# A change to a kernel

A Trainium2 kernel in raw Bass. Each change is traced through the code before it is run; then its result is given, and at the end why.

## The inputs

From the reference program:

~~~python
D_MODEL = 1024
BATCH = 1
SEQ = 256
DEPTH = 2
HEAD_DIM = 64
MOBA_HEADS = 8
MOBA_BLOCK = 256
MOBA_TOPK = 3
SB_HEADS = 8
MLA_HEADS = 8
MLA_Q_LORA = 256
MLA_KV_LORA = 128
MLA_NOPE = 64
MLA_ROPE = 32
MLA_V = 64
MLA_QK = MLA_NOPE + MLA_ROPE
ROPE_THETA = 500000.0
PARTIAL_ROT = HEAD_DIM // 4
Q_BLOCK = 128
D_FF = 2816
N_BRANCH = 3
BRANCH_W = 512
N_SUB = 3
EPS = 1e-6
MOBA_W = MOBA_HEADS * HEAD_DIM
SB_W = SB_HEADS * HEAD_DIM
SPLIT_1 = 3 * MOBA_W
SPLIT_2 = SPLIT_1 + 3 * SB_W
SPLIT_3 = SPLIT_2 + MLA_Q_LORA
SPLIT_4 = SPLIT_3 + MLA_KV_LORA
SPLIT_5 = SPLIT_4 + MLA_ROPE
N_IN = SPLIT_5 + N_BRANCH * D_MODEL
ROPE_THETA_2 = 10000.0
NORM_EPS = 1e-6
BIG = 1e9
NSA_HEADS = 8
NSA_KV_GROUPS = 2
NSA_HEADS_PER_GROUP = NSA_HEADS // NSA_KV_GROUPS
CMP_BLOCK = 32
CMP_STRIDE = 16
CMP_HIDDEN = 256
SLC_BLOCK = 64
SLC_TOPK = 16
WINDOW = 512
NSA_WIDTH = NSA_HEADS * HEAD_DIM
NSA_KV_WIDTH = NSA_KV_GROUPS * HEAD_DIM
DIFF_HEADS = 4
DIFF_QK_WIDTH = DIFF_HEADS * 2 * HEAD_DIM
def setup_inputs(seed=0):
    out = dict(first_inputs(seed))
    for name, value in second_inputs(seed + 1).items():
        if name != "x":
            out[name + "_2"] = value
    return out
def setup_inputs(seed=0):
    import zlib
    import numpy as np
    out = dict(_drawn_inputs(seed))
    spreads = {}
    factors = {'mla_q_norm': 4.281,
     'cmp_pos_k_2': 25.289,
     'cmp_k_w2_2': 2.675,
     'cmp_pos_v_2': 5.178,
     'diff_lq1_2': 4.712,
     'diff_lk1_2': 8.0,
     'diff_lq2_2': 3.483,
     'diff_lk2_2': 8.0,
     'diff_subln_2': 4.208,
     'sgu_norm_2': 8.0,
     'b_merge_2': 8.0,
     'sgu_b_2': 3.443,
     'ffn_norm_2': 2.92}
    for name, (base, spread) in spreads.items():
        noise = np.random.default_rng([zlib.crc32(name.encode()), seed]).standard_normal(out[name].shape)
        drawn = base * np.exp(spread * noise) if base else spread * noise
        out[name] = __import__('jax').numpy.asarray(drawn.astype(out[name].dtype))
    for name, factor in factors.items():
        out[name] = (out[name] * factor).astype(out[name].dtype)
    return out
~~~

## The kernel

This version passes the check below. Parts that the changes do not touch are left out, as marked.

~~~python
import math
from collections import Counter
from contextlib import ExitStack, contextmanager
import numpy as np
import concourse.bass as bass
from concourse import mybir
F32 = mybir.dt.float32
F32R = mybir.dt.float32r
I32 = mybir.dt.int32
ALU = mybir.AluOpType
ACT = mybir.ActivationFunctionType
AX = mybir.AxisListType
P = 128
S = 256
D = 1024
KD = D // P
DEPTH = 2
# ... lines 18 to 21 left out
TW = 2048
RING = 3
# ... lines 24 to 27 left out
C_CMP, N_CMP = 32, (S - 32) // 16 + 1
G = 2
# ... lines 30 to 35 left out
ADA_PER_SUB = 24
ADA_UNITS = DEPTH * 3 * ADA_PER_SUB
CONSTS = {}
# ... lines 39 to 43 left out
N_CONST = _at
N_MATRICES = CONSTS["invf"][0]
# ... lines 46 to 65 left out
N_LOADS = 2
# ... lines 67 to 98 left out
    "tile_used": 75, "ug_ready": 1, "vq_ready": 1, "vr_ready": 1, "vs_ready": 1, "vsum_ready": 1, "wt_ready":
# ... lines 100 to 106 left out
            "raw_full2": 2, "sil_ready": 2, "tile_used": 6}
# ... lines 108 to 111 left out
        self.eng, self.sems, self.n, self.loops = eng, sems, Counter(), []
# ... lines 113 to 118 left out
    def counts(self, name):
        self.n[name] += 1
        return self.sems[name], UNIT.get(name, 1)
    def next(self, name, k=1):
        self.n[name] += k
        return self.sems[name], self.value(name, self.n[name])
    def nth(self, name, n):
        assert n >= 1, (name, n)
        return self.sems[name], self.value(name, n)
    @contextmanager
    def layer(self, per):
        before = Counter(self.n)
# ... lines 131 to 136 left out
        before = Counter(self.n)
# ... lines 138 to 146 left out
def build(nc, w, ada, xin, cin, posin, const_in, block1_in, par1_in, block2_in, norms2_in, final_in, out):
    ctx = ExitStack()
    with ctx:
        def sb(name, shape, dt=F32):
            return ctx.enter_context(nc.sbuf_tensor(name, [P] + list(shape), dt))
        raw = sb("raw", [RING, TW])
        whi = sb("whi", [RING, TW], F32R)
# ... lines 154 to 156 left out
        hhi, hlo = hx[:, 0, :, :], hx[:, 1, :, :]
# ... lines 158 to 161 left out
        ff = sb("ff", [4, S])
        adat = sb("adat", [2, D])
        cact = sb("cact", [D])
        merged = sb("merged", [KD, S])
        set_a = sb("set_a", [20, S])
        set_b = sb("set_b", [12, S])
# ... lines 168 to 172 left out
        tables2 = sb("tables2", [2, S])
        const = sb("const", [N_CONST])
        blk = sb("blk", [max(N_BLOCK1, N_BLOCK2)])
# ... lines 176 to 178 left out
        x_sums = sb("x_sums", [2, 2])
        part = sb("part", [4])
        r_res = sb("r_res", [2])
        r_x = sb("r_x", [2])
        modc = sb("modc", [3, 24])
        modf = sb("modf", [3, 24])
# ... lines 185 to 193 left out
        gate_b = sb("gate_b", [24])
        idle = sb("idle", [384], F32R)
        spare = sb("spare", [1])
        ps = ctx.enter_context(nc.psum_tensor("ps", [P, 8, 512], F32))
        def c(name, rows=P):
            a, b = CONSTS[name]
            return const[0:rows, a:b]
# ... lines 201 to 206 left out
        def p1(layer, name, i=0, n=None):
            a, b = (layer * N_PAR1 + at for at in PAR1[name])
            return par1_all[:, a + i:a + i + n] if n else par1_all[:, a:b]
        sq = set_a[:, 0:8, :]
        res = set_a[:, 0:8, :].rearrange("p (t c) s -> p t (c s)", t=2)
        unit_x = set_a[:, 8:16, :].rearrange("p (t c) s -> p t (c s)", t=2)
        g_row = set_b[:, 4:8, :].rearrange("p c s -> p (c s)")
# ... lines 214 to 219 stand in the diff
        ident = c("ident")
        stat = ps[:, 6, :].rearrange("p (c s) -> p c s", c=2)
        names = ["raw_full0", "raw_full1", "raw_full2", "hi_ready", "lo_ready", "tile_used",
# ... lines 223 to 237 left out
        sems = {n: ctx.enter_context(nc.semaphore(n)) for n in names}
        s_load = ctx.enter_context(nc.semaphore("s_load"))
# ... lines 240 to 245 stand in the diff
        s_blk1 = ctx.enter_context(nc.semaphore("s_blk1"))
        s_blk2 = ctx.enter_context(nc.semaphore("s_blk2"))
        s_fnorm = ctx.enter_context(nc.semaphore("s_fnorm"))
        s_final = ctx.enter_context(nc.semaphore("s_final"))
        s_out = ctx.enter_context(nc.semaphore("s_out"))
# ... lines 251 to 271 left out
        pos_in = bufC[:, 0, 0:S].bitcast(I32)
# ... lines 273 to 304 left out
        early = adat[:, :, :].rearrange("p a (c s) -> p (a c) s", s=S)
        late = cact[:, :].rearrange("p (c s) -> p c s", s=S)
# ... lines 307 to 318 stand in the diff
                self.q, self.k, self.units, self.scale = q, k, units, scale
                self.turns, self.values, self.pair_units = turns, values, pair_units
# ... lines 321 to 333 left out
        diff = Instance(q_sb, k_sb, 8, HD ** -0.5, 4, lambda u, kb: vb[:, kb, 128 * u:128 * u + 128], 1,
                        lambda u: (0, 128), False, fused=True)
# ... lines 336 to 350 stand in the diff
                    .then_inc(sems[f"raw_full{j}"], 16)
            def load_ffn(first):
                with sp.Fori(0, NJ) as turn:
                    for j in range(RING):
                        sp.wait_ge(sems["lo_ready"], first + turn * RING + j + 1)
                        load(first + turn * RING + (RING + j), j)
            def load_mixer(first, tiles, beside):
                for k in range(tiles):
                    sp.wait_ge(sems["lo_ready"], first + k + 1)
                    load(first + (k + RING), k % RING)
                    beside(k)
            def exchange(dst, src, heads, half, ready):
                for head in heads:
                    for a, b in ((head, head + half), (head + half, head)):
                        sp.dma_start(dst[a:a + half], src[b:b + half]).then_inc(sems[ready], 16)
            def taken(n):
                sp.wait_ge(*T.nth("pj_out", T.n["pj_out"] + n))
# ... lines 368 to 406 left out
            at = DEPTH * B1_TILES + (DEPTH - 1) * B2_TILES
# ... lines 408 to 410 left out
                    sp.wait_ge(sems["lo_ready"], turn * RING + (at + MIX2_TILES + j + 1))
                    load(turn * RING + (at + MIX2_TILES + RING + j), j)
            for i in (0, 1, 3):
                t, at = i // 2, slice(i % 2 * 512, i % 2 * 512 + 512)
# ... lines 415 to 418 left out
        def _(pe):
# ... lines 420 to 422 left out
            fresh_h = [False]
            value_banks = [None, None]
            def blocks(out_ap, pairs, start=True, stop=True, skip=False):
                last = None
                for i, (sh, sl, mh, ml) in enumerate(pairs):
                    first, end = i == 0, i == len(pairs) - 1
# ... lines 429 to 455 left out
                last.then_inc(*T.counts("tile_used"))
# ... lines 457 to 490 left out
                chunk(bank, slot, 1).then_inc(*T.counts("tile_used"))
# ... lines 492 to 503 left out
            def values_lower():
# ... lines 505 to 508 left out
                last.then_inc(*T.counts("tile_used"))
            def values_upper():
                slot = tile()
                for t in range(2):
                    value_rows(slot, value_banks[t], t, 1).then_inc(*T.counts("tile_used" if t else "part_ready"))
            def project(kind):
# ... lines 515 to 518 left out
                bank = open_fill()
                last = features(bank, slot) if kind == "features" else tokens(bank, slot)
                last.then_inc(*T.counts("tile_used"))
# ... lines 522 to 534 stand in the diff
            def gate_row(i):
                pe.wait_ge(*T.next("gcol_ready"))
                for m in range(KD):
# ... lines 538 to 540 left out
            def wait_h(n):
                pe.wait_ge(*T.next("h_ready", n))
# ... lines 543 to 558 left out
            def turn(ins, u):
# ... lines 560 to 565 left out
                src = bufB[:, 0 if ins.fused else u % 2, :]
# ... lines 567 to 582 left out
            def weigh(ins, u, ready, before=lambda u: None):
# ... lines 584 to 586 left out
                units = (u, u + 1)
                o = [ps[a:b, 3, 0:S] for a, b in (ins.rows(i) for i in units)]
                first = ins.pair_units == 2 or u % 4 == 0
                for i in range(2):
                    emit = before(units[i])
                    if emit:
                        emit(o[i])
                        first = False
# ... lines 595 to 672 left out
                last.then_inc(*T.counts("tile_used"))
# ... lines 674 to 687 left out
                    rows(slot, 0, c_, 1).then_inc(*T.counts("tile_used"))
# ... lines 689 to 696 left out
                    rows(slot, 1, c_, 1).then_inc(*T.counts("tile_used"))
# ... lines 698 to 700 left out
            def wide(bank, slot, k, i, first):
                mm(ps[:, bank + i, :].rearrange("p (a s) -> p a s", a=2),
                   whi[:, slot, k * 256 + i * P:k * 256 + (i + 1) * P], hx[:, :, k, :], start=first, stop=False)
            def narrow(bank, slot, k, i, end):
                return mm(ps[:, bank + i, 0:S], wlo[:, slot, k * 256 + i * P:k * 256 + (i + 1) * P], hhi[:, k, :],
                          start=False, stop=end)
            def features_fresh(bank):
                slot = tile()
                for k in range(KD):
                    pe.wait_ge(*T.next("h_ready"))
# ... lines 711 to 715 left out
            def features_wide(bank):
                slot = T.n["lo_ready"] % RING
                pe.wait_ge(*T.nth("hi_ready", T.n["lo_ready"] + 1))
# ... lines 719 to 721 left out
                pe.wait_ge(*T.next("lo_ready"))
# ... lines 723 to 726 left out
            def gate_up():
                n = T.n["g_chunks"]
                T.n["g_chunks"] += 1
                for bank, summed in ((4, "ga_ready"), (6, "ua_ready")):
# ... lines 731 to 736 stand in the diff
                if gate is not None:
                    gate_row(gate)
                for c_, t in ((0, 0), (1, 0), (0, 1), (1, 1)):
                        last = blocks(ps[:, 2 * t + c_, :],
                                      [(yhi[:, parity, cc, t * P:(t + 1) * P], ylo[:, parity, cc, t * P:(t + 1) * P],
                                        whi[:, slot, cc * D + c_ * 512:cc * D + (c_ + 1) * 512],
                                        wlo[:, slot, cc * D + c_ * 512:cc * D + (c_ + 1) * 512]) for cc in range(2)],
                                      start=first, stop=end, skip=True)
# ... lines 745 to 752 stand in the diff
                    for parity in (1, 0):
                        gate_up()
                        down(parity)
                gate_up()
                down(1)
                down(0, end=True, gate=gate)
                if not more:
                    return
                keep_busy(28, 7)
                turn_rows()
# ... lines 763 to 775 stand in the diff
                    for i in range(4):
                        project("features")
# ... lines 778 to 792 left out
                    features(open_fill(), slot, width=128, chunks=1).then_inc(*T.counts("tile_used"))
# ... lines 794 to 804 left out
                                .then_inc(*T.counts("tile_used"))
# ... lines 806 to 827 left out
                                last.then_inc(*T.counts("tile_used" if i == 3 else "part_ready"))
# ... lines 829 to 845 left out
                                last.then_inc(*T.counts("tile_used" if t == 1 else "part_ready"))
# ... lines 847 to 888 left out
                        tokens(open_fill(), slot).then_inc(*T.counts("tile_used"))
                    slot = tile()
                    features(open_fill(), slot, width=128, chunks=1).then_inc(*T.counts("tile_used"))
# ... lines 892 to 909 left out
                            last.then_inc(*T.counts("tile_used"))
# ... lines 911 to 1027 left out
        def _(act):
            T = Tally(act, sems)
            A = nc.scalar.activation
            def split_high():
                k = T.n["hi_ready"]
                slot = k % RING
                act.wait_ge(*T.next(f"raw_full{slot}"))
                if k - (RING - 1) >= 1:
                    act.wait_ge(*T.nth("tile_used", k - (RING - 1)))
                A(whi[:, slot, :], raw[:, slot, :], ACT.Copy).then_inc(*T.counts("hi_ready"))
            def split_ahead():
                if T.n["hi_ready"] < T.n["tile_used"] + RING:
                    split_high()
            def tile_done(wait=True):
                split_ahead()
                if wait:
                    act.wait_ge(*T.next("tile_used"))
                else:
                    T.n["tile_used"] += 1
# ... lines 1047 to 1056 left out
                act.wait_ge(*T.nth("tile_used", T.n["tile_used"]))
# ... lines 1058 to 1073 left out
            def side(c_):
                return slice(512 * c_, 512 * c_ + 512)
            def add_square(src, t, c_, sums):
                return A(res[:, t, side(c_)], src, ACT.Square, accum_out=sums[:, t, c_:c_ + 1])
            def first_half(sums, t, col):
                act.drain()
                A(part[:, col:col + 1], sums[:, t, 0:1], ACT.Identity, bias=c("eps"), scale=1.0 / D)
            def row_root(sums, t, col, dst, ready, after=None):
                act.drain()
                if after:
                    act.wait_ge(*T.next(after))
                A(part[:, col:col + 1], sums[:, t, 1:2], ACT.Ln, bias=part[:, col:col + 1], scale=1.0 / D)
                act.drain()
                A(dst[:, t:t + 1], part[:, col:col + 1], ACT.Exp, scale=-0.5).then_inc(*ready)
# ... lines 1088 to 1096 left out
            def unit_rows(order, more=True):
# ... lines 1098 to 1105 left out
                A(unit_x[:, 1, side(0)], x[:, 1, side(0)], ACT.Copy, scale=r_x[:, 1:2]).then_inc(*T.counts("u1_ready"))
# ... lines 1107 to 1122 left out
            def sublayer_begin(gain, shift=None, new_gain=True):
                if new_gain:
                    act.wait_ge(*T.next("mods_ready"))
                for m in range(KD):
                    if m % 2 == 0:
                        act.wait_ge(*T.next("tr_ready"))
                    src = ps[:, H_BANK[m // 2], m % 2 * S:(m % 2 + 1) * S]
                    if shift is None:
                        A(hhi[:, m, :], src, ACT.Copy, scale=gain[:, m:m + 1]).then_inc(*T.counts("t2_ready"))
                        continue
# ... lines 1133 to 1138 stand in the diff
                A(dst, ps[:, 3, 0:S], ACT.Copy).then_inc(*T.counts("yhi_ready"))
            def exps(ins, u, t0):
                act.wait_ge(*T.next("sm_ready"))
                if u >= 2:
                    act.wait_ge(*T.nth("t_ready", t0 + (u // 2 if ins.fused else u - 1)))
                for i, (a, b) in enumerate(((0, 128), (128, 384))):
                    last = A(bufB[:, u % 2, a:b], bufA[:, u % 2, a:b], ACT.Exp, bias=nmax[:, u % 2, i:i + 1],
                             scale=-1.0, accum_out=esum[:, u % 2, i:i + 1])
                last.then_inc(*T.counts("e_ready"))
            def turned(ins, u, o0):
# ... lines 1149 to 1152 left out
                A(bufC[:, u % 2, :], ps[:, bank, 0:384], ACT.Copy).then_inc(*T.counts("pt_ready"))
# ... lines 1154 to 1199 left out
            def gate(i, columns, later):
# ... lines 1201 to 1205 left out
                for j in range(2):
                    last = A(gs[:, 2 * i + j, :], bank[:, j * S:(j + 1) * S], ACT.Identity if later else ACT.Tanh,
                             scale=0.5, bias=columns[:, j:j + 1])
                last.then_inc(*T.counts("pj_out"))
            def gate_into(dst, n, half, i, free):
# ... lines 1211 to 1214 left out
                for j in range(2):
                    last = A(dst[:, 2 * i + j, :], bank[:, j * S:(j + 1) * S], ACT.Tanh, scale=0.5,
                             bias=gate_b[:, c0 + j:c0 + j + 1])
# ... lines 1218 to 1244 left out
            def output_projection(plain):
                tile_done(False)
                tile_done(False)
                split_ahead()
                sublayer_end(plain, ACROSS, ("bank_done", "tile_used", "bank_done", "tile_used"), split_ahead)
# ... lines 1250 to 1256 stand in the diff
                        act.wait_ge(*T.nth("gu_free", T.n["sil_ready"]))
                    A(gate_sum, ps[:, 4:6, S:2 * S], ACT.Copy).then_inc(*T.counts("gb_ready"))
                    split_ahead()
                    act.wait_ge(*T.next("ga_ready"))
                    A(gate_sum, gate_sum, ACT.Silu).then_inc(*T.counts("sil_ready"))
                    act.wait_ge(*T.next("tile_used"))
                    A(up_sum, ps[:, 6:8, S:2 * S], ACT.Copy).then_inc(*T.counts("ub_ready"))
                gate_up()
                gate_up()
                tile_done(False)
                with T.loop((NJ - 3) // 2, FFN_BODY):
# ... lines 1268 to 1312 stand in the diff
                        take(set_a[:, 2 * i:2 * i + 2, :])
                    tile_done(False)
# ... lines 1315 to 1333 left out
                    A(cq_raw[:, 2, :], taken()[:, 0:S], ACT.Copy).then_inc(*T.counts("pj_out"))
# ... lines 1335 to 1532 left out
        def _(v):
# ... lines 1534 to 1542 left out
            def split_low():
                slot = T.n["lo_ready"] % RING
                v.wait_ge(*T.next("hi_ready"))
                tt(wlo[:, slot, :], raw[:, slot, :], whi[:, slot, :].bitcast(F32), ALU.subtract)\
                    .then_inc(*T.counts("lo_ready"))
            def tile_done(wait=True):
                if T.n["lo_ready"] < T.n["tile_used"] + RING:
                    split_low()
                if wait:
                    v.wait_ge(*T.next("tile_used"))
                else:
                    T.n["tile_used"] += 1
# ... lines 1555 to 1559 left out
            def shift_scale(layer, s):
                v.drain()
                tt(modf[:, s, 0:16], modc[:, s, 0:16], p1(layer, "ada_b", 24 * s, 16), ALU.add)
                v.drain()
                stt(out=modf[:, s, 8:16], in0=modf[:, s, 8:16], scalar=1.0, in1=p1(layer, "norm_pre", 8 * s, 8),
                    op0=ALU.add, op1=ALU.mult)
                v.drain()
            def gate_of(layer, s, weight):
                v.drain()
                tt(modf[:, s, 16:24], modc[:, s, 16:24], p1(layer, "ada_b", 24 * s + 16, 8), ALU.add)
                v.drain()
                stt(out=modf[:, s, 16:24], in0=modf[:, s, 16:24], scalar=1.0, in1=p1(layer, "norm_post", 8 * s, 8),
                    op0=ALU.add, op1=ALU.mult)
                if weight != 1.0:
                    v.drain()
                    ts(modf[:, s, 16:24], modf[:, s, 16:24], weight, None, ALU.mult)
                v.drain()
            def root():
                v.wait_ge(*T.next("rstd_ready"))
            def side(c_):
                return slice(512 * c_, 512 * c_ + 512)
# ... lines 1581 to 1640 left out
            def sublayer_begin(gain=None):
                for m in range(KD):
                    if gain is not None:
                        if m % 2 == 0:
                            v.wait_ge(*T.next("t2_ready", 2))
                        stt(out=hlo[:, m, :], in0=ps[:, H_BANK[m // 2], m % 2 * S:(m % 2 + 1) * S],
                            scalar=gain[:, m:m + 1], in1=hhi[:, m, :].bitcast(F32), op0=ALU.mult,
                            op1=ALU.subtract).then_inc(*T.counts("h_ready"))
                        continue
                    v.wait_ge(*T.next("t2_ready"))
                    if m < HI_BY_SCALAR:
                        nc.vector.tensor_copy(hhi[:, m, :], h32[:, m, :])
                        v.drain()
                    tt(hlo[:, m, :], h32[:, m, :], hhi[:, m, :].bitcast(F32), ALU.subtract)\
                        .then_inc(*T.counts("h_ready"))
                split_low()
            def new_gain():
                v.nop().then_inc(*T.counts("mods_ready"))
            def new_gate():
                v.nop().then_inc(*T.counts("gcol_ready"))
# ... lines 1661 to 1781 left out
            def output_projection(plain, after=lambda: None):
# ... lines 1783 to 1787 left out
                split_low()
                sublayer_end(plain, ACROSS, ("bank_done", "tile_used", "bank_done", "tile_used"))
# ... lines 1790 to 1796 stand in the diff
                    if own is not None:
                        ada_unit(modc[:, 2, own + i:own + i + 1])
                    elif ada_units == 3:
                        ada_unit(adac[:, i:i + 1])
                def ada(step, turn=None, count=ada_units):
                    def units():
# ... lines 1803 to 1805 left out
                        at = 16 + 3 * step if ada_units == 3 else 2 * (step - 2)
                        if turn is not None:
                            at = turn * (2 * ada_units) + at
                        nc.vector.tensor_copy(modulations[:, bass.ds(at, count)], adac[:, 0:count])
                        v.drain()
# ... lines 1811 to 1821 stand in the diff
                    tt(up_sum, up_sum, ps[:, 6:8, 0:S], ALU.add).then_inc(*T.counts("ua_ready"))
                    v.drain()
                    v.wait_ge(*T.next("sil_ready"))
                    tt(a32, gate_sum, up_sum, ALU.mult).then_inc(*T.counts("gu_free"))
                    v.drain()
                    parity = chunk[0] % 2
                    chunk[0] += 1
                    nc.vector.tensor_copy(yhi[:, parity, 0:2, :], a32)
                    v.drain()
# ... lines 1831 to 1842 stand in the diff
                extra = {3: ADA_BESIDE_1, 2: ADA_BESIDE_2, 0: {}}[ada_units]
                with T.loop((NJ - 3) // 2, {**FFN_BODY, **extra}) as turn:
                    for i in range(2):
# ... lines 1846 to 1850 left out
                last_tile_done(more)
                T.n["tile_used"] += 1
                ada(10, count=2)
# ... lines 1854 to 1867 stand in the diff
                r = tables2[:, i, :]
                stt(out=r, in0=kf, scalar=-PI2[0], in1=ang, op0=ALU.mult, op1=ALU.add)
# ... lines 1870 to 1874 left out
                if i == 0:
                    ts(r, r, math.pi / 2, None, ALU.add)
                else:
# ... lines 1878 to 1904 stand in the diff
                    def rope_moba(i):
                        x_ = set_a[:, 2 * i:2 * i + 2, :]
# ... lines 1907 to 1954 left out
                            if T.n["lo_ready"] < T.n["tile_used"] + RING:
# ... lines 1956 to 1976 left out
                    if layer == DEPTH - 1:
                        v.nop().then_inc(sems["block1_over"], 1)
# ... lines 1979 to 1993 left out
                    more = layer < DEPTH - 1
                    def last_gate():
                        gate_of(layer, 2, 0.5)
                        new_gate()
                        if more:
# ... lines 1999 to 2005 stand in the diff
                    sublayer_begin(norms2_all[:, 16 * layer:16 * layer + 8])
                    v.wait_ge(s_blk2, layer * 16 + 16)
                    ts(gate_b[:, 0:24], c2("b_merge"), 0.5, None, ALU.mult)
                    def rope_copy(i):
# ... lines 2010 to 2014 left out
                        tt(turned, turned, scaled, ALU.add).then_inc(*T.counts("rope_done"))
# ... lines 2016 to 2030 left out
                    for kind in range(2):
                        pos = c2("pos")[:, 16 * kind:16 * kind + 16]
                        for g in range(G):
                            for half in range(2):
                                src = x2[:, kind, g, 16 * half:16 * half + 240].rearrange("p (n c) -> p c n", c=16)
                                dst = xb32[kind].rearrange("p (c g n) -> p c g n", g=G, n=N_CMP)[:, 8 * half:8 * half + 8, g, :]
# ... lines 2037 to 2146 left out
                    tt(set_b[:, 0:4, :], set_b[:, 0:4, :], u_act, ALU.mult).then_inc(*T.counts("gh_pre"))
# ... lines 2148 to 2165 left out
        @block.gpsimd
        def _(g):
# ... lines 2168 to 2174 stand in the diff
                g.dma_start(adat[:, i, :], ada[16 + i]).then_inc(sems[f"ada_full{i}"], 16)
            g.dma_start(tables[:, :, :], block1_in[:, N_BLOCK1:N_BLOCK1 + 4 * S]
                        .rearrange("p (a s) -> p a s", a=4)).then_inc(s_blk1, 16)
            g.dma_start(blk[:, 0:N_BLOCK1], block1_in[:, 0:N_BLOCK1]).then_inc(s_blk1, 16)
            with g.Fori(0, (ADA_UNITS - 16) // 2 - 1) as turn:
                for i in range(2):
                    g.wait_ge(sems["ada_used"], turn * 2 + i + 1)
                    g.dma_start(adat[:, i, :], ada[bass.ds(turn * 2 + (18 + i), 1), :, :]
                                .rearrange("a p n -> p (a n)")).then_inc(sems[f"ada_full{i}"], 16)
            g.wait_ge(sems["block1_over"], 1)
            for l in range(DEPTH):
                if l:
                    g.wait_ge(sems["mix_done"], l)
                g.dma_start(blk[:, 0:N_BLOCK2], block2_in[l]).then_inc(s_blk2, 16)
                g.wait_ge(s_blk2, 16 * (l + 1))
                wt = c2("sgu_wT").rearrange("p (g t) -> p g t", g=4)
                g.affine_select(out=wt, in_=wt, compare_op=ALU.is_ge, fill=0.0, base=0, pattern=[[0, 4], [1, P]],
                                channel_multiplier=-1).then_inc(sems["wt_ready"], 1)
            g.wait_ge(sems["mix_done"], DEPTH)
            g.dma_start(final_row, final_in.partition_broadcast(P)).then_inc(s_fnorm, 16)
PI2 = (6.28125, 2029.0 / 2 ** 20, 2 * math.pi - 6.28125 - 2029.0 / 2 ** 20)
ROUND = 1.5 * 2.0 ** 23
def constants():
# ... lines 2198 to 2220 left out
    def rotation(n_rot, size, start):
        h = n_rot // 2
        fr = np.power(f(500000.0), -np.arange(0, n_rot, 2, dtype=f) / f(n_rot)).astype(f)
        ang = (np.arange(S, dtype=f)[:, None] * fr[None, :]).astype(f)
# ... lines 2225 to 2250 left out
def weight_tiles(inp):
# ... lines 2252 to 2256 left out
    def ffn(wg, wu, wd):
        def down(j):
            put(slab(wd[256 * j:256 * j + 256], 0, D))
        for j in range(NJ):
            put(slab(wg, 256 * j))
            put(slab(wu, 256 * j))
            if j >= 1:
                down(j - 1)
        down(NJ - 1)
# ... lines 2266 to 2295 left out
        last = inp["mix_w_branch"][l, 2]
# ... lines 2297 to 2303 left out
    for l in range(DEPTH):
# ... lines 2305 to 2313 left out
        def gate(b, half, i):
# ... lines 2315 to 2349 left out
    const, block1 = constants()
    ada = inp["ada_w"].reshape(DEPTH, D, 3 * ADA_PER_SUB, P).transpose(0, 2, 3, 1).reshape(ADA_UNITS, P, D)
# ... lines 2352 to 2383 left out
~~~

## The check

Each version is built for the chip and then run in the instruction-level simulator with its race detector on. The run must end, and the outputs must be finite and agree with the reference within bounds. A version can fail by a data race, a semaphore race, a deadlock, NaN or inf, wrong values, a read of memory that it has not written, or a refusal by the build. The simulator fills memory that was never written with NaN and refuses most reads of bytes that still belong to an earlier tile.

## Change 1, to the kernel above

~~~diff
--- before.py
+++ after.py
@@ -214,6 +214,7 @@
         h32 = merged
         HI_BY_SCALAR = 5
         H_BANK = (6, 7, 0, 1)
+        FIRST_H_BANK = (0, 1, 2, 3)
         ACROSS = ((0, 0), (1, 0), (0, 1), (1, 1))
         ALONG = ((0, 0), (0, 1), (1, 0), (1, 1))
         final_row = adat[:, 0, :]
@@ -240,6 +241,8 @@
         s_x = ctx.enter_context(nc.semaphore("s_x"))
         s_first = [ctx.enter_context(nc.semaphore(f"s_first{i}")) for i in range(16)]
         s_c = ctx.enter_context(nc.semaphore("s_c"))
+        s_eps = ctx.enter_context(nc.semaphore("s_eps"))
+        s_base = ctx.enter_context(nc.semaphore("s_base"))
         s_idle = ctx.enter_context(nc.semaphore("s_idle"))
         s_const = ctx.enter_context(nc.semaphore("s_const"))
         s_pos = ctx.enter_context(nc.semaphore("s_pos"))
@@ -307,12 +310,14 @@
         def gates_at(n, half):
             return early[:, 4 * half:4 * half + 4, :] if n == 1 else late if (n, half) == (2, 1) else gs
         cmpl = bufB[:, 0, 0:240]
-        first_ada = [raw[:, 1 + i // 2, (i % 2) * D:(i % 2 + 1) * D] for i in range(4)]
+        first_ada = [set_a[:, 8:12, :].rearrange("p a s -> p (a s)"), set_a[:, 12:16, :].rearrange("p a s -> p (a s)")]
+        first_ada += [raw[:, j, i * D:(i + 1) * D] for j in (0, 2) for i in range(2)]
         first_ada += [t.rearrange("p a s -> p (a s)") for t in
-                      (set_b[:, 0:4, :], set_b[:, 4:8, :], set_b[:, 8:12, :], set_a[:, 16:20, :],
-                       merged[:, 0:4, :], merged[:, 4:8, :], ff[:, :, :])]
-        first_ada += [adat[:, 0, :], adat[:, 1, :]]
-        first_ada += [first_ada[2], first_ada[3], first_ada[4]]
+                      (set_b[:, 0:4, :], set_b[:, 4:8, :], set_b[:, 8:12, :], set_a[:, 0:4, :], set_a[:, 4:8, :],
+                       set_a[:, 16:20, :], ff[:, :, :])]
+        first_ada += [adat[:, 0, :], adat[:, 1, :], blk[:, 0:D]]
+        def first_unit(i):
+            return i // 2 + 8 * (i % 2)
         class Instance:
             def __init__(self, q, k, units, scale, turns, values, pair_units, rows, double_turn, fused=False,
                          halves=True):
@@ -336,15 +341,13 @@
         @block.sync
         def _(sp):
             sp.dma_start(cact[:, :], cin.partition_broadcast(P)).then_inc(s_c, 16)
-            sp.dma_start(raw[:, 0, :], w[0]).then_inc(sems["raw_full0"], 16)
-            for i in (2, 4, 6, 8, 10, 12):
-                sp.dma_start(first_ada[i], ada[i]).then_inc(s_first[i], 16)
-            for i in (13, 14, 15):
-                sp.wait_ge(sems["first_used"], i - 10)
-                sp.dma_start(first_ada[i], ada[i]).then_inc(s_first[i], 16)
-            for j, used in ((1, 2), (2, 15)):
-                sp.wait_ge(sems["first_used"], used)
-                sp.dma_start(raw[:, j, :], w[j]).then_inc(sems[f"raw_full{j}"], 16)
+            for i in range(0, 16, 2):
+                if i == 6:
+                    sp.wait_ge(sems["first_used"], 4)
+                    sp.dma_start(raw[:, 0, :], w[0]).then_inc(sems["raw_full0"], 16)
+                sp.dma_start(first_ada[i], ada[first_unit(i)]).then_inc(s_first[i], 16)
+            sp.wait_ge(sems["first_used"], 6)
+            sp.dma_start(raw[:, 2, :], w[2]).then_inc(sems["raw_full2"], 16)
             T = Tally(sp, sems)
             def load(at, j):
                 sp.dma_start(raw[:, j, :], w[bass.ds(at, 1), :, :].rearrange("a p n -> p (a n)"))\
@@ -522,13 +525,13 @@
             def keep_busy(n, bank):
                 for _ in range(n):
                     mm(ps[:, bank, 0:S], idle[:, 0:P], idle[:, P:P + S], start=True, stop=True)
-            def turn_rows():
+            def turn_rows(banks=H_BANK):
                 for t in range(2):
                     for c_ in range(2):
                         pe.wait_ge(*T.next("u1_ready" if (t, c_) == (1, 0) else "u_ready"))
                         for m in range(4 * c_, 4 * c_ + 4):
                             at = (m % 2) * S + t * P
-                            last = nc.tensor.transpose(ps[:, H_BANK[m // 2], at:at + P],
+                            last = nc.tensor.transpose(ps[:, banks[m // 2], at:at + P],
                                                        unit_x[:, t, m * P:(m + 1) * P], ident)
                             if t and m % 2:
                                 last.then_inc(*T.counts("tr_ready"))
@@ -731,6 +734,42 @@
                     if n >= 1:
                         pe.wait_ge(*T.nth(summed, n))
                     (features_fresh if fresh_h[0] else features_wide)(bank).then_inc(*T.counts("tile_used"))
+            def first_gate_up():
+                T.n["g_chunks"] += 1
+                fresh_h[0] = False
+                gate, up = (4, 0), (6, 1)
+                def wides(to, k):
+                    for i in range(2):
+                        wide(*to, k, i, k == 0)
+                def narrows(to, k):
+                    for i in range(2):
+                        last = narrow(*to, k, i, k == KD - 1)
+                    return last
+                pe.wait_ge(*T.nth("hi_ready", 1))
+                for k in range(4):
+                    pe.wait_ge(*T.next("h_ready"))
+                    wides(gate, k)
+                pe.wait_ge(*T.next("lo_ready"))
+                for k in range(4):
+                    narrows(gate, k)
+                pe.wait_ge(*T.nth("hi_ready", 2))
+                for k in range(4):
+                    wides(up, k)
+                pe.wait_ge(*T.next("lo_ready"))
+                for k in range(4):
+                    narrows(up, k)
+                for k in range(4, KD):
+                    pe.wait_ge(*T.next("h_ready"))
+                    wides(gate, k)
+                    last = narrows(gate, k)
+                    if k < 6:
+                        wides(up, k)
+                        narrows(up, k)
+                last.then_inc(*T.counts("tile_used"))
+                for k in range(6, KD):
+                    wides(up, k)
+                    last = narrows(up, k)
+                last.then_inc(*T.counts("tile_used"))
             def down(parity, first=False, end=False, gate=None):
                 slot = tile()
                 pe.wait_ge(*T.next("a_ready"))
@@ -745,8 +784,11 @@
                         if end and not (t and c_):
                             last.then_inc(*T.counts("bank_done"))
                 last.then_inc(*T.counts("tile_used"))
-            def ffn(gate=None, more=True):
-                gate_up()
+            def ffn(gate=None, more=True, first=False):
+                if first:
+                    first_gate_up()
+                else:
+                    gate_up()
                 gate_up()
                 down(0, first=True)
                 with T.loop((NJ - 3) // 2, FFN_BODY):
@@ -763,13 +805,12 @@
                 keep_busy(8, 2)
             pe.wait_ge(s_const, 16)
             pe.wait_ge(s_idle, 1)
-            turn_rows()
-            pe.wait_ge(sems["first_used"], 16)
-            keep_busy(8, 2)
+            turn_rows(FIRST_H_BANK)
+            keep_busy(20, 7)
             for layer in range(DEPTH):
                 with T.layer(LAYER1):
                     fresh_h[0] = True
-                    ffn(0)
+                    ffn(0, first=layer == 0)
                     fresh_h[0] = True
                     free6[0] = None
                     pe.wait_ge(s_blk1, 32)
@@ -1133,6 +1174,25 @@
                     for dst in (h32, hhi) if m >= HI_BY_SCALAR else (h32,):
                         last = A(dst[:, m, :], src, ACT.Identity, scale=gain[:, m:m + 1], bias=shift[:, m:m + 1])
                     last.then_inc(*T.counts("t2_ready"))
+            def first_pieces():
+                T.n["mods_ready"] += 1
+                act.wait_ge(s_base, 1)
+                for m in range(KD):
+                    if m == 4:
+                        act.wait_ge(sems["raw_full1"], 16)
+                        A(whi[:, 1, :], raw[:, 1, :], ACT.Copy).then_inc(sems["hi_ready"], 1)
+                    act.wait_ge(sems["first_used"], 2 * m + 2)
+                    A(modf[:, 0, m:m + 1], modc[:, 0, m:m + 1], ACT.Identity, bias=p1(0, "ada_b", m, 1))
+                    A(modf[:, 0, 8 + m:9 + m], modc[:, 0, 8 + m:9 + m], ACT.Identity,
+                      scale=p1(0, "norm_pre", m, 1), bias=gate_b[:, m:m + 1])
+                    act.drain()
+                    if m % 2 == 0:
+                        act.wait_ge(*T.next("tr_ready"))
+                    src = ps[:, FIRST_H_BANK[m // 2], m % 2 * S:(m % 2 + 1) * S]
+                    for dst in (h32, hhi):
+                        last = A(dst[:, m, :], src, ACT.Identity, scale=modf[:, 0, 8 + m:9 + m],
+                                 bias=modf[:, 0, m:m + 1])
+                    last.then_inc(*T.counts("t2_ready"))
             def pair_taken(dst, n_units):
                 T.n["o_ready"] += n_units
                 act.wait_ge(*T.nth("o_ready", T.n["o_ready"]))
@@ -1250,7 +1310,7 @@
             def last_tile_done(more):
                 if more:
                     split_ahead()
-            def ffn(plain, more=True):
+            def ffn(plain, more=True, sines=False):
                 def gate_up():
                     tile_done()
                     if T.n["sil_ready"] >= 1:
@@ -1268,45 +1328,51 @@
                     for _ in range(2):
                         gate_up()
                         tile_done(False)
+                if sines:
+                    act.wait_ge(sems["ang_ready"], 1)
+                    A(tables2[:, :, :], tables2[:, :, :], ACT.Sin).then_inc(sems["tab_ready"], 1)
                 gate_up()
                 use_ln_exp()
                 last_tile_done(more)
                 T.n["tile_used"] += 1
                 last_tile_done(more)
                 sublayer_end(plain, ALONG, ("bank_done", "bank_done", "bank_done", "tile_used"), more=more)
-            act.dma_start(pos_in, posin.partition_broadcast(P)).then_inc(s_pos, 16)
-            act.dma_start(const[:, N_MATRICES:], const_in[:, N_MATRICES:]).then_inc(s_pos, 16)
+            act.dma_start(first_ada[1], ada[first_unit(1)]).then_inc(s_first[1], 16)
+            act.dma_start(first_ada[3], ada[first_unit(3)]).then_inc(s_first[3], 16)
+            act.dma_start(const[:, N_MATRICES:], const_in[:, N_MATRICES:]).then_inc(s_eps, 16)
             act.dma_start(const[:, 0:N_MATRICES], const_in[:, 0:N_MATRICES]).then_inc(s_const, 16)
-            for i in (0, 1, 3, 5, 7, 9, 11):
-                act.dma_start(first_ada[i], ada[i]).then_inc(s_first[i], 16)
-            act.wait_ge(s_pos, 32)
+            act.preload_act_table_set("silu_and_others")
             act.wait_ge(s_c, 16)
             A(cact[:, :], cact[:, :], ACT.Silu).then_inc(*T.counts("c_ready"))
-            act.wait_ge(*T.next("ang_ready"))
-            A(tables2[:, :, :], tables2[:, :, :], ACT.Sin).then_inc(*T.counts("tab_ready"))
+            for i in range(5, 16, 2):
+                if i == 11:
+                    act.dma_start(raw[:, 1, :], w[1]).then_inc(sems["raw_full1"], 16)
+                act.dma_start(first_ada[i], ada[first_unit(i)]).then_inc(s_first[i], 16)
+            act.dma_start(pos_in, posin.partition_broadcast(P)).then_inc(s_pos, 16)
             use_ln_exp()
-            split_high()
+            act.wait_ge(s_eps, 16)
             act.wait_ge(s_x, 16)
-            for t, c_ in ((0, 0), (1, 0), (0, 1), (1, 1)):
-                add_square(x[:, t, side(c_)], t, c_, x_sums)
-                if c_ == 0:
-                    first_half(x_sums, t, 2 + t)
-                if (t, c_) == (0, 1):
-                    row_root(x_sums, 0, 2, r_x, T.counts("x_rms"))
-            row_root(x_sums, 1, 3, r_x, T.counts("x_rms"))
+            act.wait_ge(sems["first_used"], 2)
+            for t in range(2):
+                A(unit_x[:, t, :], x[:, t, :], ACT.Square, accum_out=x_sums[:, t, 0:1])
+            act.drain()
+            A(r_x[:, :], x_sums[:, :, 0], ACT.Ln, bias=c("eps"), scale=1.0 / D)
+            act.drain()
+            A(r_x[:, :], r_x[:, :], ACT.Exp, scale=-0.5)
             act.drain()
             for t, c_ in ALONG:
                 A(unit_x[:, t, side(c_)], x[:, t, side(c_)], ACT.Copy, scale=r_x[:, t:t + 1])\
                     .then_inc(*T.counts("u1_ready" if (t, c_) == (1, 0) else "u_ready"))
+            split_high()
             T.n["hi_ready"] += 1
             T.n["raw_full1"] += 1
             for layer in range(DEPTH):
                 with T.layer(LAYER1):
-                    sublayer_begin(modf[:, 0, 8:16], modf[:, 0, 0:8])
                     if layer == 0:
-                        act.wait_ge(sems["raw_full1"], 16)
-                        A(whi[:, 1, :], raw[:, 1, :], ACT.Copy).then_inc(sems["hi_ready"], 1)
-                    ffn(False)
+                        first_pieces()
+                    else:
+                        sublayer_begin(modf[:, 0, 8:16], modf[:, 0, 0:8])
+                    ffn(False, sines=layer == 0)
                     sublayer_begin(modf[:, 1, 8:16], modf[:, 1, 0:8])
                     for i in range(4):
                         tile_done()
@@ -1790,7 +1856,7 @@
             def last_tile_done(more):
                 if more:
                     split_low()
-            def ffn(ada_units=0, after=lambda: None, more=True, plain=False, own_gate=None):
+            def ffn(ada_units=0, after=lambda: None, more=True, plain=False, own_gate=None, beside=lambda i: None, fresh=False):
                 chunk = [0]
                 modulations = modc[:, :, :].rearrange("p a b -> p (a b)")
                 def unit(i, own):
@@ -1811,11 +1877,14 @@
                     if ada_units == 0 or (ada_units == 2 and turn is None):
                         return
                     units()
-                def gate_up(own=None):
+                def gate_up(own=None, fresh=False):
                     v.drain()
-                    tile_done(False)
+                    if not fresh:
+                        tile_done(False)
                     v.wait_ge(*T.next("gb_ready"))
                     tt(gate_sum, gate_sum, ps[:, 4:6, 0:S], ALU.add).then_inc(*T.counts("ga_ready"))
+                    if fresh:
+                        tile_done(False)
                     unit(0, own)
                     tile_done(False)
                     v.wait_ge(*T.next("ub_ready"))
@@ -1831,12 +1900,14 @@
                     tt(ylo[:, parity, 0:2, :], a32, yhi[:, parity, 0:2, :].bitcast(F32), ALU.subtract)\
                         .then_inc(*T.counts("a_ready"))
                     unit(1, own)
-                gate_up(own_gate)
+                gate_up(own_gate, fresh)
                 if own_gate is not None:
                     unit(2, own_gate)
                 ada(0)
+                beside(0)
                 gate_up(own_gate if own_gate is None else own_gate + 3)
                 tile_done(False)
+                beside(1)
                 if own_gate is not None:
                     unit(2, own_gate + 3)
                 ada(1)
@@ -1854,14 +1925,16 @@
                 if not plain:
                     take_gate()
                 sublayer_end(plain, ALONG, ("bank_done", "bank_done", "bank_done", "tile_used"), more)
-            v.wait_ge(s_pos, 32)
             posf, ang, kf = bufA[:, 0, 0:S], bufA[:, 1, 0:S], bufB[:, 0, 0:S]
-            nc.vector.tensor_copy(posf, pos_in[:, :])
-            v.drain()
-            ts(ang, posf, c("invf"), None, ALU.mult)
-            v.drain()
-            for i, quarter in enumerate((0.25, 0.0)):
-                ts(kf, ang, 1.0 / (2 * math.pi), quarter, ALU.mult, ALU.add)
+            def angles(i):
+                if i == 0:
+                    v.wait_ge(s_eps, 16)
+                    v.wait_ge(s_pos, 16)
+                    nc.vector.tensor_copy(posf, pos_in[:, :])
+                    v.drain()
+                    ts(ang, posf, c("invf"), None, ALU.mult)
+                    v.drain()
+                ts(kf, ang, 1.0 / (2 * math.pi), 0.0 if i else 0.25, ALU.mult, ALU.add)
                 v.drain()
                 ts(kf, kf, ROUND, ROUND, ALU.add, ALU.subtract)
                 v.drain()
@@ -1878,27 +1951,46 @@
                     ts(r, r, c("rsign"), None, ALU.mult)
                 v.drain()
                 last = ts(r, r, -3.1415925, 3.1415925, ALU.max, ALU.min)
-            last.then_inc(*T.counts("ang_ready"))
+                if i == 1:
+                    last.then_inc(sems["ang_ready"], 1)
             v.wait_ge(*T.next("c_ready"))
-            for i in range(16):
-                v.wait_ge(s_first[i], 16)
-                nc.vector.tensor_tensor_reduce(first_ada[i], first_ada[i], cact[:, :], 1.0, 0.0, ALU.mult, ALU.add,
-                                               modc[:, 0, i:i + 1]).then_inc(*T.counts("first_used"))
-                if i == 5:
-                    split_low()
-            T.n["x_rms"] += 2
+            def first(*units):
+                for i in units:
+                    u = first_unit(i)
+                    v.wait_ge(s_first[i], 16)
+                    nc.vector.tensor_tensor_reduce(first_ada[i], first_ada[i], cact[:, :], 1.0, 0.0, ALU.mult, ALU.add,
+                                                   modc[:, 0, u:u + 1]).then_inc(sems["first_used"], 1)
+            def first_low(*pieces):
+                for m in pieces:
+                    v.wait_ge(*T.next("t2_ready"))
+                    tt(hlo[:, m, :], h32[:, m, :], hhi[:, m, :].bitcast(F32), ALU.subtract)\
+                        .then_inc(*T.counts("h_ready"))
+            first(0, 1)
+            v.wait_ge(s_load, 16 * N_LOADS)
+            stt(out=gate_b[:, 0:8], in0=p1(0, "ada_b", 8, 8), scalar=1.0, in1=p1(0, "norm_pre", 0, 8),
+                op0=ALU.add, op1=ALU.mult).then_inc(s_base, 1)
+            first(2, 3, 4, 5, 6, 7, 8, 9)
+            split_low()
             T.n["u_ready"] += 3
-            v.wait_ge(s_load, 16 * N_LOADS)
             cos1, sin1 = tables[:, 0, :], tables[:, 1, :]
             cosm, sinm = tables[64:96, 2, :], tables[64:96, 3, :]
             for layer in range(DEPTH):
                 with T.layer(LAYER1):
                     if layer == 0:
-                        shift_scale(0, 0)
                         new_gain()
-                    sublayer_begin()
+                        first_low(0)
+                        first(10, 11)
+                        first_low(1, 2, 3)
+                        first(12, 13)
+                        split_low()
+                        first_low(4, 5)
+                        first(14, 15)
+                        first_low(6, 7)
+                    else:
+                        sublayer_begin()
                     ts(gate_b[:, 0:24], p1(layer, "b_gate"), 0.5, None, ALU.mult)
-                    ffn(ada_units=3, after=lambda: (gate_of(layer, 0, 0.5), new_gate(), shift_scale(layer, 1), new_gain()))
+                    ffn(ada_units=3, after=lambda: (gate_of(layer, 0, 0.5), new_gate(), shift_scale(layer, 1), new_gain()),
+                        beside=angles if layer == 0 else lambda i: None, fresh=layer == 0)
                     sublayer_begin()
                     v.wait_ge(s_const, 16)
                     v.wait_ge(s_blk1, 32)
@@ -1999,7 +2091,7 @@
                             shift_scale(layer + 1, 0)
                             v.nop().then_inc(sems["mods_ready"], 1)
                     ffn(ada_units=2 if more else 0, after=last_gate, own_gate=18)
-            v.wait_ge(*T.next("tab_ready"))
+            v.wait_ge(sems["tab_ready"], 1)
             cos2, sin2 = tables2[:, 0, :], tables2[:, 1, :]
             for layer in range(DEPTH):
                 with T.layer(LAYER2):
@@ -2168,7 +2260,7 @@
             g.memset(idle[:, :].bitcast(F32), 1.0).then_inc(s_idle, 1)
             g.dma_start(par1_all[:, :], par1_in).then_inc(s_load, 16)
             g.dma_start(norms2_all[:, :], norms2_in[:, 0:16 * DEPTH]).then_inc(s_load, 16)
-            g.wait_ge(s_first[3], 16)
+            g.wait_ge(s_first[1], 16)
             g.dma_start(x[:, :, :], xin).then_inc(s_x, 16)
             g.wait_ge(sems["first_used"], 16)
             for i in range(2):
~~~

### Trace

1. Hunks in order.
- `FIRST_H_BANK = (0, 1, 2, 3)`: the first transposes move from PSUM banks 6, 7, 0, 1.
- Two new semaphores, `s_eps` and `s_base`.
- `first_ada`: sixteen new landing places. Units 0,1 = set_a 8:16; 2,3 = raw slot 0; 4,5 = raw slot 2; 6-8 = set_b; 9,10 = set_a 0:8; 11 = set_a 16:20; 12 = ff; 13,14 = adat; 15 = `blk[:, 0:D]`. `first_unit` permutes the units.
- sync: even units, with w[0] and w[2] behind `first_used` 4 and 6.
- PE: `turn_rows(banks)`, `first_gate_up`, `keep_busy(20, 7)`; the wait for `first_used` 16 is removed.
- ACT: `first_pieces`, late Sin, new prologue with full-row Squares; w[1] moves to this queue.
- DVE: `angles` beside the FFN, `first`, `first_low`, `s_base`, and `fresh` order in `gate_up`; `x_rms` is no longer counted.
- gpsimd: x waits on `s_first[1]`.

2. Does the permutation give the right columns? `first_unit(2m)` = m and `first_unit(2m+1)` = m + 8. Both the DMA source `ada[first_unit(i)]` and the result `modc[:, 0, u:u + 1]` use it. DVE takes i in the order 0..15, so `first_used` = i + 1. ACT waits `2 * m + 2`: m=0 needs 2 (columns 0, 8); m=3 needs 8 (3, 11); m=7 needs 16 (7, 15). Each wait covers exactly the pair read.

3. Are landing places overwritten too early?
- w[0] into raw 0 waits for 4, so units 2 and 3 are consumed. w[2] waits for 6, covering 4 and 5. w[1] enters raw 1, which no unit uses now.
- ACT's Square writes `unit_x` = set_a 8:16 after `first_used` 2, covering units 0 and 1. It no longer writes `res` = set_a 0:8, where 9 and 10 may still be landing.
- adat and blk are reloaded by gpsimd after `first_used` 16.
- `merged` is no landing place any more, so `first_pieces` may write h32 while units arrive.
- ff (unit 12): the first FFN elementwise writes follow `tile_used` 1, which needs h_ready 8, after unit 15.
The width of blk against D = 1024 rests on `N_BLOCK1` and `N_BLOCK2`, whose definitions are left out.

4. Is the modulation arithmetic equal? Before: (modc + ada_b + 1) * norm_pre. Now `gate_b[:, 0:8]` = (ada_b[8:16] + 1) * norm_pre, and ACT forms modc * norm_pre + gate_b, which expands to the same. The shift is modc + ada_b[m]. par1_all is read by DVE after `s_load` and by ACT after `s_base`, which follows that. `act.drain()` stands between the two modf writes and their use as scale and bias. DVE overwrites gate_b only after `first_low(6, 7)` has met t2_ready 8, beyond ACT's last read.

5. Can the new chain deadlock? Sync issues units 0, 2, 4 before its first wait; ACT issues 1 and 3 first. DVE reaches 4 with these, freeing w[0]. ACT then needs `first_used` 2, x and eps; none depends on later ACT work, and its odd DMAs were issued before those waits. `split_high` meets raw_full0.
DVE does units 0..9, then `split_low` with hi_ready 1. ACT m=0..3 needs at most 8, so t2 reaches 4. At m=4 it needs raw_full1 (issued earlier) and `first_used` 10. DVE passes t2 1, does 10, 11 (12), passes t2 2..4, does 12, 13 (14), and meets hi_ready 2 from ACT's m=4 copy. t2 5 and 6 need 10 and 12; then 14, 15 give 16 for m=6, 7. No cycle.

6. PE by hand: hi 1, h 1..4, lo 1, hi 2, lo 2, h 5..8. DVE gives lo 1 before h 1, and lo 2 before h 5. At k=4 and 5 both gate and up are done; at 6 and 7 gate only, then the final loop gives up its 6 and 7. Each bank sees `wide` with start at k=0 only, and the narrow with end at k=7 comes last. Groups lie in banks 4,5 and 6,7. The Trainium skill (PSUM page) says first_mm clears only the bank containing the output, so interleaving across banks does not wipe partial sums. `keep_busy` in bank 7 is overwritten by the start there.

7. Bank conflicts: ACT reads banks 0..3 for h. PE raises tr_ready on the last transpose of a bank (t=1, odd m), then leaves that bank. Could `down` hit them early? It waits a_ready, behind tile_used, behind h_ready 8. DVE reads SBUF h32 here, so it does not share a bank with ACT.

8. Tallies. DVE enters layer 0 with lo_ready 1, and one `split_low` inside makes 2, as `sublayer_begin` did. Fresh `tile_done(False)`: 2 < 0 + 3, lo 3 needs hi 3; ACT raises hi 3 in its `tile_done` before gb_ready. The next: 3 < 1 + 3, lo 4 needs hi 4, which ACT produces right after gb_ready, itself behind tile_used 1. That order cannot block. PE adds g_chunks 1, tile_used 2, h_ready 8; ACT adds tr_ready 4, t2_ready 8, mods_ready 1. `new_gain()` still gives the skipped mods_ready increment. The two x_rms counts vanish on both printed sides.
u_ready: ACT's ALONG gives u, u, u1, u, matching PE's order exactly.

9. Does a second increment of raw_full1 mix with ACT's wait for 16? The sync load of w[4] waits lo_ready 2, which follows hi_ready 2, which follows that wait. raw_full0 and raw_full2 follow the same pattern.

10. r_x: each Square accumulates a full row into `x_sums[:, t, 0:1]`; a drain; Ln(sum/D + eps); a drain; Exp with -0.5; a drain. The unwritten second columns are not read. `use_ln_exp()` now precedes the wait for `s_eps`; its body is left out, as is the builder's treatment of `preload_act_table_set`.

11. Angles: posf and ang in bufA, kf in bufB, position in bufC, now live during the first FFN. DVE waits `s_eps` and `s_pos`, both 16. `angles(0)` follows the first chunk and `angles(1)` the second, outside the loop; ang persists between. The drain opening `gate_up` orders the calls. ang_ready is raised once at i=1; ACT waits after its loop, so each side meets it. tab_ready 1 is awaited before tables2 is read. Whether an FFN scratch aliases bufA or bufB stands in lines left out; the printed FFN lines name neither.

12. Weighing: no printed line breaks. The riskiest new access is the in-place use of `unit_x` and raw slot 0 as landing places, closed by `act.wait_ge(sems["first_used"], 2)` and `sp.wait_ge(sems["first_used"], 4)`. What remains is unseen: blk's width, `use_ln_exp`, aliases of bufA. The forecast is a pass.

Verdict before the run: it passes the check (chance of passing: 80 in 100).

### Result

The version passed the check. It also gave the right result on a Trainium2 chip.

## Why change 1 passed

A near version failed with a semaphore race:

~~~text
SemaphoreRace: Activation (I-12769) waits for semaphore $222 s_pos >= 16, which can be met by Activation (I-12755) (incremented it to 16) and also by Activation (I-12766) (incremented it to 32): on hardware the wait may pass after either.
~~~

From that version to this one (the hunks that bear on the fault; 5 others are left out):

~~~diff
--- before.py
+++ after.py
@@ -242,4 +242,5 @@
         s_first = [ctx.enter_context(nc.semaphore(f"s_first{i}")) for i in range(16)]
         s_c = ctx.enter_context(nc.semaphore("s_c"))
+        s_eps = ctx.enter_context(nc.semaphore("s_eps"))
         s_base = ctx.enter_context(nc.semaphore("s_base"))
         s_idle = ctx.enter_context(nc.semaphore("s_idle"))
@@ -1335,5 +1340,5 @@
             act.dma_start(first_ada[1], ada[first_unit(1)]).then_inc(s_first[1], 16)
             act.dma_start(first_ada[3], ada[first_unit(3)]).then_inc(s_first[3], 16)
-            act.dma_start(const[:, N_MATRICES:], const_in[:, N_MATRICES:]).then_inc(s_pos, 16)
+            act.dma_start(const[:, N_MATRICES:], const_in[:, N_MATRICES:]).then_inc(s_eps, 16)
             act.dma_start(const[:, 0:N_MATRICES], const_in[:, 0:N_MATRICES]).then_inc(s_const, 16)
             act.preload_act_table_set("silu_and_others")
@@ -1341,9 +1346,12 @@
             A(cact[:, :], cact[:, :], ACT.Silu).then_inc(*T.counts("c_ready"))
             for i in range(5, 16, 2):
+                if i == 11:
+                    act.dma_start(raw[:, 1, :], w[1]).then_inc(sems["raw_full1"], 16)
                 act.dma_start(first_ada[i], ada[first_unit(i)]).then_inc(s_first[i], 16)
             act.dma_start(pos_in, posin.partition_broadcast(P)).then_inc(s_pos, 16)
             use_ln_exp()
-            act.wait_ge(s_pos, 16)
+            act.wait_ge(s_eps, 16)
             act.wait_ge(s_x, 16)
+            act.wait_ge(sems["first_used"], 2)
             for t in range(2):
                 A(unit_x[:, t, :], x[:, t, :], ACT.Square, accum_out=x_sums[:, t, 0:1])
@@ -1922,4 +1929,6 @@
             def angles(i):
                 if i == 0:
+                    v.wait_ge(s_eps, 16)
+                    v.wait_ge(s_pos, 16)
                     nc.vector.tensor_copy(posf, pos_in[:, :])
                     v.drain()
~~~

The easiest place to break was ACT's prologue. It now waits for the constants before `bias=c("eps")` is read, while `pos_in` is needed only later by `angles`. The kernel before the change put both loads on `s_pos` and waited for the full 32 on ACT and on DVE, which no single load can supply.

The near version kept both loads on `s_pos` but waited with `act.wait_ge(s_pos, 16)`. The message says that wait can be met by I-12755 (to 16) and also by I-12766 (to 32). These are likely the `const[:, N_MATRICES:]` and `pos_in` loads, in issue order.

Issue order does not help: the Trainium skill's DMA page states that completion is not FIFO per issuing engine, and that two DMAs in flight on one semaphore can fill a count before the first has landed. `Ln` could then read `eps` early; on a chip this was not run.

Here the constants raise `s_eps` and the position raises `s_pos`, 16 each and once. ACT has `act.wait_ge(s_eps, 16)`, and `angles(0)` waits for both before reading `pos_in` and `c("invf")`. The deciding rule here is that a DMA increment which the wait does not count must be ordered after the wait or after the increments that it counts, and the message reports a wait that breaks it; the skill page gives the hardware reason.

The trace in hindsight. The forecast was right. The real risk was met only in passing: step 11 notes that DVE waits for `s_eps` and `s_pos`, "both 16", and step 10 names the wait for `s_eps`, but neither asks how many DMAs raise each one. Step 9 asks that question only for `raw_full1` and, by the same pattern, for `raw_full0` and `raw_full2`. The recounts hold: `first_used` 2, 10 and 16 at m = 0, 4 and 7, and `hi_ready` 3 and 4 in the fresh chunk. Doubts about the width of `blk`, the body of `use_ln_exp`, `preload_act_table_set` and aliases of `bufA` rested on left-out lines; the simulator pass settles them for the check, and the correct chip result shows no harm there in that run.

To carry over. When a change lets one consumer start after only one of two DMAs that shared a semaphore, count every increment of that semaphore. For two such DMAs in flight, as here, a wait below the full total needs a semaphore of its own, unless the increments it does not count are ordered after the wait or after those it counts; issuing both DMAs from one queue does not give that order.
